# A change to a kernel

A Trainium2 kernel in Tile. Each change is traced through the code before it is run; then its result is given, and at the end why.

## The inputs

From the reference program:

~~~python
D_MODEL = 1024
BATCH = 1
SEQ = 256
DEPTH = 2
DEC_BATCH = 8
DEC_SEQ = 4
PAST_LEN = 2048
PAGE_SIZE = 128
N_A_LAYERS = DEPTH // 2
N_B_LAYERS = DEPTH - N_A_LAYERS
GLA_HEADS = 4
GLA_QK = D_MODEL // 2
GLA_V = D_MODEL
GLA_DK = GLA_QK // GLA_HEADS
GLA_DV = GLA_V // GLA_HEADS
GLA_RANK = 16
GLA_TAU = 16.0
GLA_CHUNK = 64
GLA_IN = 2 * GLA_QK + GLA_V + GLA_RANK + GLA_V
GLA_NORM_EPS = 1e-6
DIL_HEADS = 16
DIL_HD = D_MODEL // DIL_HEADS
DIL_WINDOWS = (128, 512, 2048)
DIL_DILATIONS = (1, 4, 16)
N_GROUPS = len(DIL_WINDOWS)
MAX_WINDOW = max(DIL_WINDOWS)
DIL_SCALE = DIL_HD ** -0.5
ROPE_THETA = 10000.0
D_FF = 2816
FFN_RES = 0.5
ALPHA = (2 * DEPTH) ** 0.25
BETA = (8 * DEPTH) ** -0.25
LN_EPS = 1e-5
N_MOD = 9
kernel_name = 'yoco_gla_dilated_macaron_step'
_drawn_inputs = setup_inputs
def setup_inputs(seed: int = 0) -> dict:
    key = jax.random.key(seed)
    ks = iter(jax.random.split(key, 32))
    def nrm(shape, s):
        return jax.random.normal(next(ks), shape, jnp.float32) * s
    wb = min(MAX_WINDOW, PAST_LEN)
    return {
        'x_prompt': nrm((BATCH, SEQ, D_MODEL), 1.0),
        'x_sample': nrm((DEC_BATCH, DEC_SEQ, D_MODEL), 1.0),
        'state_gla': nrm((N_A_LAYERS, DEC_BATCH, GLA_HEADS, GLA_DK, GLA_DV), 1.0),
        'cache_k': nrm((DEC_BATCH, wb, DIL_HEADS, DIL_HD), 1.0),
        'cache_v': nrm((DEC_BATCH, wb, DIL_HEADS, DIL_HD), 1.0),
        'c_prompt': nrm((BATCH, D_MODEL), 1.0),
        'c_sample': nrm((DEC_BATCH, D_MODEL), 1.0),
        'w_ada': nrm((DEPTH, D_MODEL, N_MOD * D_MODEL), 0.01),
        'b_ada': nrm((DEPTH, N_MOD * D_MODEL), 0.01),
        'ln_g': 1.0 + nrm((DEPTH, 3, D_MODEL), 0.02),
        'ln_b': nrm((DEPTH, 3, D_MODEL), 0.02),
        'w_ffn1_up': nrm((DEPTH, D_MODEL, 2 * D_FF), D_MODEL ** -0.5),
        'w_ffn1_down': nrm((DEPTH, D_FF, D_MODEL), D_FF ** -0.5 * BETA),
        'w_ffn2_up': nrm((DEPTH, D_MODEL, 2 * D_FF), D_MODEL ** -0.5),
        'w_ffn2_down': nrm((DEPTH, D_FF, D_MODEL), D_FF ** -0.5 * BETA),
        'w_in_a': nrm((N_A_LAYERS, D_MODEL, GLA_IN), D_MODEL ** -0.5),
        'w_gate2_a': nrm((N_A_LAYERS, GLA_RANK, GLA_QK), GLA_RANK ** -0.5),
        'b_gate_a': nrm((N_A_LAYERS, GLA_QK), 0.1),
        'g_onorm_a': 1.0 + nrm((N_A_LAYERS, GLA_DV), 0.02),
        'w_out_a': nrm((N_A_LAYERS, GLA_V, D_MODEL), GLA_V ** -0.5 * BETA),
        'w_ada_kv': nrm((D_MODEL, 2 * D_MODEL), 0.01),
        'b_ada_kv': nrm((2 * D_MODEL,), 0.01),
        'w_kv': nrm((D_MODEL, 2 * DIL_HEADS * DIL_HD), D_MODEL ** -0.5),
        'w_q_b': nrm((N_B_LAYERS, D_MODEL, N_GROUPS * DIL_HEADS * DIL_HD), D_MODEL ** -0.5),
        'w_out_b': nrm((N_B_LAYERS, DIL_HEADS * DIL_HD, D_MODEL), (DIL_HEADS * DIL_HD) ** -0.5 * BETA),
    }
def setup_inputs(seed=0):
    import zlib
    import numpy as np
    out = dict(_drawn_inputs(seed))
    spreads = {}
    factors = {'g_onorm_a': 8.0, 'b_ada_kv': 3.975}
    for name, (base, spread) in spreads.items():
        noise = np.random.default_rng([zlib.crc32(name.encode()), seed]).standard_normal(out[name].shape)
        drawn = base * np.exp(spread * noise) if base else spread * noise
        out[name] = jnp.asarray(drawn.astype(out[name].dtype))
    for name, factor in factors.items():
        out[name] = (out[name] * factor).astype(out[name].dtype)
    return out
~~~

## The kernel

This version passes the check below. Parts that the changes do not touch are left out, as marked.

~~~python
import math
from collections import deque
from contextlib import ExitStack
import numpy as np
import concourse.bass as bass
from concourse import mybir
F32 = mybir.dt.float32
F32R = mybir.dt.float32r
BF16 = mybir.dt.bfloat16
U8 = mybir.dt.uint8
AF = mybir.ActivationFunctionType
ALU = mybir.AluOpType
AX = mybir.AxisListType
PSUM = bass.MemoryType.PSUM
P = 128
D = 1024
DC = D // P
NP = 256
NB = 8
TS = 4
NS = NB * TS
NT = NP + NS
FF = 2816
FC = FF // P
DEPTH = 2
ALPHA = (2 * DEPTH) ** 0.25
FFN_RES = 0.5
LN_EPS = 1e-5
GLA_H = 4
DK = 128
DV = 256
GLA_EPS = 1e-6
TAU = 16.0
PAST = 2048
DILS = (1, 4, 16)
WINS = (128, 512, 2048)
NEG = -1.0e30
LEVELS = (64, 32, 16, 8, 4, 2, 1)
RAW_BUFS = 11
SPLIT_BUFS = 4
GAP = 2
ON_DVE = (0, 1, 4)
NQ = 72
J2 = 96
GAPS = (1, 1, 4, 1)
START = 5
def host_constants():
    c = {}
    c["ident"] = np.eye(P, dtype=np.float32)
    half = 32
    inv = (10000.0 ** (-np.arange(half) / half)).astype(np.float32)
    pos = np.concatenate([np.arange(NP), np.tile(PAST + np.arange(TS), NB)]).astype(np.float32)
    ang = (inv[:, None].astype(np.float32) * pos[None, :]).astype(np.float32)
    cos, sin = np.cos(ang).astype(np.float32), np.sin(ang).astype(np.float32)
    t = np.stack([np.concatenate([cos, cos]), np.concatenate([-sin, sin])])
    c["rope"] = np.ascontiguousarray(np.tile(t, (1, 2, 1)).transpose(1, 0, 2))
    c["ropeq"] = c["rope"] * np.float32(0.125)
    i = np.arange(P)
    c["tri"] = (i[:, None] <= i[None, :]).astype(np.float32)
    n = np.arange(NS)
    bt = (n[:, None] <= n[None, :]) & (n[:, None] // TS == n[None, :] // TS)
    c["btri"] = bt.astype(np.float32)
    pm = np.zeros((P, len(LEVELS) + 1, P), np.float32)
    j_, i_ = i[:, None], i[None, :]
    pm[:, 0] = j_ == i_
    for x, s in enumerate(LEVELS):
        pm[:, x + 1] = (j_ // (2 * s) == i_ // (2 * s)) & (j_ % (2 * s) < s) & (i_ % (2 * s) >= s)
    c["gmask"] = pm
    c["gdiag"] = pm[:, 0].astype(np.float32)
    sm = np.zeros((P, 3, P), np.float32)
    same = j_ // NS == i_ // NS
    sm[:, 0] = pm[:, 0]
    for x, s in enumerate((2, 1)):
        sm[:, x + 1] = same & (j_ // (2 * s) == i_ // (2 * s)) & (j_ % (2 * s) < s) & (i_ % (2 * s) >= s)
    c["smask"] = sm
    c["qbm"] = np.broadcast_to((n[None, :] // TS == np.arange(NB)[:, None]), (P, NB, NS)).astype(np.float32).copy()
    c["kbm"] = ((i[:, None] % NS) // TS == np.arange(NB)[None, :]).astype(np.float32)
    m0 = np.full((P, 3, 128), NEG, np.float32)
    m1 = np.full((P, 3, 256), NEG, np.float32)
    for g, (w, dl) in enumerate(zip(WINS, DILS)):
        d = i[:, None] - np.arange(128)[None, :]
        m0[:, g][(d >= 0) & (d <= w) & (d % dl == 0)] = 0
        d = 128 + i[:, None] - np.arange(256)[None, :]
        m1[:, g][(d >= 0) & (d <= w) & (d % dl == 0)] = 0
    c["pmask"] = np.concatenate([m0.reshape(P, -1), m1.reshape(P, -1)], axis=1)
    tr = i % TS
    g0 = np.zeros((P, TS, 33), np.float32)
    for tp in range(TS):
        g0[:, tp, 0] = np.where(tp < tr, NEG, 0)
        g0[:, tp, 32] = np.where(tp <= tr, 0, NEG)
# ... lines 91 to 103 left out
class Stream:
    def __init__(self, nc, pool, jobs, pin):
        self.nc, self.pool, self.jobs, self.pin = nc, pool, jobs, pin
        self.nd = self.np = self.nx = self.rel = 0
        self.pieces = [(i, k0, min(n, j["nk"] - k0)) for i, j in enumerate(jobs) for n in (min(4, 1024 // j["nc"]),)
                       for k0 in range(0, j["nk"], n)]
        self.parts = [x for x, (i, k0, nk) in enumerate(self.pieces) if jobs[i]["kind"] == "w"]
        self.raw, self.split, self.freed, self.of = {}, {}, set(), {}
        for x, (i, k0, nk) in enumerate(self.pieces):
            self.of.setdefault(i, []).append(x)
        self.handlers = {}
    def pump(self, upto=10 ** 9):
        while self.nd < upto and self.nd < len(self.pieces) and self.nd < self.rel + RAW_BUFS:
            i, k0, nk = self.pieces[self.nd]
            t = self.pool.tile([P, 1024], F32, name=f"raw{self.nd}", tag="raw", bufs=RAW_BUFS)
            v = t[0:self.jobs[i].get("rows", P), 0:nk * self.jobs[i]["nc"]].rearrange("p (k c) -> p k c", k=nk)
            self.load(v, self.jobs[i], k0, nk)
            self.raw[self.nd] = v
            self.nd += 1
    def load(self, v, j, k0, nk):
        if j["kind"] == "first":
            for m in range(2):
                self.nc.sync.dma_start(v[:, :, 256 * m:256 * m + 256], j["src"][:, k0:k0 + nk, m])
        elif "tiles" in j:
            self.nc.sync.dma_start(v[:, 0, :], j["tiles"][k0])
        else:
            self.nc.sync.dma_start(v, j["src"][:, k0:k0 + nk, :])
    def free(self, i):
        self.freed.update(self.of[i])
        self.release()
    def release(self):
        while self.rel in self.freed:
            self.rel += 1
        self.pump()
    def rows(self, i):
        v = [self.raw.pop(x) for x in self.of[i]]
        return v, [t[:, k, :] for t in v for k in range(t.shape[1])]
    def part(self, low="dve"):
        x = self.parts[self.np]
        if x >= self.nd:
            return None
        self.np += 1
        i = self.pieces[x][0]
        self.split_part(self.split.setdefault(i, Weight()), self.jobs[i], self.raw.pop(x), f"{x}", low)
        self.freed.add(x)
        self.release()
        return True
    def split_part(self, w, j, src, name, low="dve"):
        cols, nk = j["nc"], src.shape[1]
        hv, lo = [self.pool.tile([P, 1024], F32R, name=q + name, tag=q, bufs=SPLIT_BUFS)[:, 0:nk * cols]
                  .rearrange("p (k c) -> p k c", c=cols) for q in ("hi", "lo")]
        self.pin("act", self.nc.scalar.activation(hv, src, AF.Copy))
        eng = self.nc.vector if low == "dve" else self.nc.gpsimd
        self.pin(low, eng.tensor_tensor(out=lo, in0=src, in1=hv.bitcast(F32), op=ALU.subtract))
        w.append([y.rearrange("p k (m c) -> p m k c", c=min(P, cols)) for y in (hv, lo)])
    def aside(self, t, j):
        v = t.rearrange("p (k c) -> p k c", c=j["nc"])
        self.load(v, j, 0, j["nk"])
        return v
    def prep(self, i):
        self.pump()
        while self.np < len(self.parts) and self.pieces[self.parts[self.np]][0] <= i and self.part():
            pass
    def more(self, n, low="dve"):
        self.pump()
        while n and self.np < len(self.parts) and self.part(low):
            n -= 1
    def fill(self, limit=None):
        while self.nx < len(self.jobs) and self.jobs[self.nx]["kind"] == "ada":
            if limit is not None:
                if limit == 0:
                    return
                limit -= 1
            i = self.nx
            self.prep(i + 1)
            self.nx += 1
            self.handlers["ada"](self.jobs[i], self.rows(i)[1])
            self.free(i)
    def take(self, key):
        self.fill()
        i = self.nx
        assert self.jobs[i]["key"] == key, (self.jobs[i]["key"], key)
        self.prep(i + (self.jobs[i]["kind"] != "first"))
        self.nx += 1
        if self.jobs[i]["kind"] == "w":
            return self.split.pop(i)
        return i, *self.rows(i)
def weight_job(key, w, c0, cols, k0=0, nk=8):
    src = w[k0 * P:(k0 + nk) * P, c0:c0 + cols].rearrange("(k p) c -> p k c", p=P)
    return dict(kind="w", key=key, src=src, nk=nk, nc=cols)
# ... lines 194 to 207 left out
def ada_src(I, l, mod, i):
    w = I["w_ada"][l] if l < DEPTH else I["w_ada_kv"]
    return w[2 * i * P:(2 * i + 2) * P, mod * D:(mod + 1) * D].rearrange("(k p) c -> p k c", p=P)
def job_list(I):
    def ada(l, mod):
        for i in range(4):
            yield dict(kind="ada", key=("ada", l, mod, i), src=ada_src(I, l, mod, i), nk=2, nc=D)
    def adas(*which):
        return [j for l, m in which for j in ada(l, m)]
    def ffn(l, n):
        up, dn = I[f"w_ffn{n}_up"][l], I[f"w_ffn{n}_down"][l]
        out = []
        for i in range(FC // 2):
            out.append(weight_job(("a", l, n, i), up, 256 * i, 256))
            out.append(weight_job(("u", l, n, i), up, FF + 256 * i, 256))
        for cb in range(4):
            for q, (k0, nk) in enumerate(((0, 8), (8, 8), (16, 6))):
                out.append(weight_job(("d", l, n, cb, q), dn, 256 * cb, 256, k0, nk))
        return out
# ... lines 227 to 249 left out
    for j in range(4):
        for h in range(2):
            src = I["w_ada"][0, 4 * h * P:4 * h * P + 4 * P, 0:2 * D].rearrange("(k p) (m c) -> p k m c", p=P, m=2)
            jobs.append(dict(kind="first", key=("first", j, h), src=src[:, :, :, 256 * j:256 * j + 256], nk=4, nc=512))
    x = GAP
    jobs += weave(ffn(0, 1)[2:], adas((0, 2), (0, 3), (0, 4)), lead=2, span=28) + adas((0, 5))[2:] + adas((0, 6))[:x]
    jobs += weave(gla + wr[:2], adas((0, 6))[x:] + adas((0, 7)), lead=5) + [st[0], st[1], wr[2], st[2], st[3], wr[3]] + wo + adas((0, 8))[1:] + adas((1, 0))[:x]
    jobs += weave(ffn(0, 2), adas((1, 0))[x:] + adas((1, 1), (2, 0), (2, 1)), lead=4, span=30)
    jobs += adas((1, 2))[2:] + adas((1, 3))[:x] + kv
    jobs += weave(ffn(1, 1), adas((1, 3))[x:] + adas((1, 4)), lead=4, span=30) + adas((1, 5))[2:] + adas((1, 6))[:x]
    jobs += weave(wq, adas((1, 6))[x:] + adas((1, 7)), lead=4) + ca + wob + adas((1, 8))[2:]
    jobs += ffn(1, 2)
    return jobs
def cache_job(I, name, g, b, tp, key):
    c = I[name][b].rearrange("s h e -> s (h e)")
    if g == 1:
        v = c[1536:2048, :].rearrange("(j t) f -> j t f", t=4)
        return dict(kind="r", key=key, src=v[:, 2 * tp:2 * tp + 2, :], nk=2, nc=D)
    v = c.rearrange("(j t) f -> j t f", t=16)
    tiles = [v[32 * i:32 * i + 32, 0:TS, :] for i in ((0, 1) if tp == 0 else (2,))]
    return dict(kind="r", key=key, tiles=tiles, nk=len(tiles), nc=D)
def body(tc, I, O, C, dbg=None):
    nc = tc.nc
    ctx = ExitStack()
    cp = ctx.enter_context(tc.tile_pool(name="cp", bufs=1))
    pp = ctx.enter_context(tc.tile_pool(name="pp", bufs=1))
    sp = ctx.enter_context(tc.tile_pool(name="sp", bufs=1))
    psA = ctx.enter_context(tc.tile_pool(name="psA", bufs=4, space=PSUM))
    psB = ctx.enter_context(tc.tile_pool(name="psB", bufs=3, space=PSUM))
    psD = ctx.enter_context(tc.tile_pool(name="psD", bufs=1, space=PSUM))
    uid = [0]
    def nm(s):
        uid[0] += 1
        return f"{s}_{uid[0]}"
    def bankA():
        return psA.tile([P, 512], F32, name=nm("pa"), tag="pa", bufs=4)
    def bankB():
        return psB.tile([P, 512], F32, name=nm("pb"), tag="pb", bufs=3)
    def dump(name, ap):
        if dbg is not None:
            dbg(nc, name, ap)
    V, A, G, T = nc.vector, nc.scalar, nc.gpsimd, nc.tensor
    def bc(ap, axis, n):
        u = ap.unsqueeze(axis)
        shape = list(u.shape)
        shape[axis] = n
        return u.to_broadcast(shape)
    ident = cp.tile([P, P], F32, name="ident")
    ones = cp.tile([P, P], F32, name="ones")
    eps_ln = cp.tile([P, 1], F32, name="eps_ln")
    eps_gla = cp.tile([P, 1], F32, name="eps_gla")
# ... lines 301 to 304 left out
    mods = cp.tile([P, 160, 9], F32, name="mods")
    bT = cp.tile([P, 160], F32, name="bT")
    gT = cp.tile([P, 96 + 2], F32, name="gT")
    cT = cp.tile([P, DC, 32], F32, name="cT")
    G.memset(cT, 0.0)
    ax = pp.tile([P, DC, NT], F32, name="ax")
    z = pp.tile([P, DC, NT], F32, name="z")
    def split_pair():
        return [pp.tile([P, DC, NT], F32R, name=nm(t), tag=t, bufs=1) for t in ("xh", "xl")]
    chains = {}
    def pin(chain, ins):
        last = chains.get(chain)
        if last is not None:
            tc.add_manual_dep(ins.ins, last.ins.name, mybir.DependencyInfo(mybir.DependencyClass.NoSync,
                              mybir.DependencyReason.DATA), reason="order")
        chains[chain] = ins
        return ins
    S = Stream(nc, sp, job_list(I), pin)
    adap = ctx.enter_context(tc.tile_pool(name="adap", bufs=1))
    mstack = ExitStack()
    mkp = mstack.enter_context(tc.tile_pool(name="mkp", bufs=1))
    gm = mkp.tile([P, len(LEVELS) + 1, P], U8, name="gm")
    sm = mkp.tile([P, 3, P], U8, name="sm")
    fstack = ExitStack()
    fp0 = fstack.enter_context(tc.tile_pool(name="fp0", bufs=1))
    jfirst = [weight_job(None, I["w_ffn1_up"][0], FF * i, 256) for i in range(2)]
    with tc.tile_pool(name="init", bufs=1) as ip:
        craw = ip.tile([72, P], F32, name="craw")
        A.dma_start(craw[0:8, :], I["c_prompt"].rearrange("b (k p) -> (b k) p", p=P))
        A.dma_start(craw[8:72, :], I["c_sample"].rearrange("b (k p) -> (b k) p", p=P))
        warm = ip.tile([P, 1], F32, name="warm0")
        A.activation(warm, eps_ln, AF.Silu)
        S.pump(4)
        xp = ip.tile([P, 2, D], F32, name="xp")
        nc.sync.dma_start(xp, I["x_prompt"][0].rearrange("(t p) d -> p t d", p=P))
        xs = ip.tile([NS, D], F32, name="xs")
        nc.sync.dma_start(xs, I["x_sample"].rearrange("b t d -> (b t) d"))
        wfirst = [S.aside(fp0.tile([P, 2048], F32, name=nm("w0"), tag=f"w{i}"), j) for i, j in enumerate(jfirst)]
        S.pump()
        ba = ip.tile([72, 2, P], F32, name="ba")
        A.dma_start(ba, I["b_ada"].rearrange("l (r c) -> r l c", c=P))
        bb = ip.tile([114, P], F32, name="bb")
        A.dma_start(bb[0:16, :], I["b_ada_kv"].rearrange("(r c) -> r c", c=P))
        A.dma_start(bb[16:64, :], I["ln_g"].rearrange("l s (r c) -> (l s r) c", c=P))
        A.dma_start(bb[64:112, :], I["ln_b"].rearrange("l s (r c) -> (l s r) c", c=P))
        A.dma_start(bb[112:114, :], I["g_onorm_a"].rearrange("o (r c) -> (o r) c", c=P))
        sc = ip.tile([72, P], F32, name="sc")
        A.activation(sc, craw, AF.Silu)
        pc = bankA()
        T.transpose(pc[:, 0:72], sc, ident[0:72, 0:72])
        V.tensor_copy(cT[:, :, 0:9], pc[:, 0:72].rearrange("p (b k) -> p k b", k=DC))
        pb = bankA()
        for l in range(2):
            T.transpose(pb[:, 72 * l:72 * l + 72], ba[:, l, :], ident[0:72, 0:72])
        T.transpose(pb[:, 144:258], bb, ident[0:114, 0:114])
        V.tensor_copy(bT, pb[:, 0:160])
        V.tensor_copy(gT, pb[:, 160:258])
        lng = lambda l, s: gT[:, (3 * l + s) * 8:(3 * l + s) * 8 + 8]
        lnb = lambda l, s: gT[:, 48 + (3 * l + s) * 8:48 + (3 * l + s) * 8 + 8]
        gon = gT[:, 96:98]
        for c in range(DC):
            px = bankA()
            for t in range(2):
                T.transpose(px[:, P * t:P * t + P], xp[:, t, P * c:P * c + P], ident)
            T.transpose(px[:, NP:NT], xs[:, P * c:P * c + P], ident[0:NS, 0:NS])
            V.tensor_copy(z[:, c, :], px[:, 0:NT])
            A.mul(ax[:, c, :], z[:, c, :], ALPHA)
    cur = dict(ps=None, half=1, pend=None)
    def ada_step(j, raw):
        _, l, mod, i = j["key"]
        if cur["ps"] is None:
            cur["ps"] = psD.tile([P, 512], F32, name=nm("pd"), tag="pd", bufs=1)
        if i == 0:
            cur["half"] ^= 1
        ps = cur["ps"][:, 256 * cur["half"]:256 * cur["half"] + 256]
        for kk in range(2):
            k = 2 * i + kk
            for q in range(4):
                T.matmul(ps[32 * q:32 * q + 32, :], lhsT=cT[:, k, :], rhs=raw[kk][:, 256 * q:256 * q + 256],
                         start=(k == 0), stop=(k == DC - 1), tile_position=(0, 32 * q))
        if i == 1:
            ada_flush()
        if i == 3:
            sb = adap.tile([P, 256], F32, name=nm("adas"), tag="xm", bufs=2)
            A.activation(sb, ps, AF.Copy)
            cur["pend"] = (l * 72 + mod * 8, sb)
    def ada_flush():
        if cur["pend"] is None:
            return
        base, sb = cur["pend"]
        cur["pend"] = None
        pf = bankB()
        for h in range(2):
            T.transpose(pf[:, P * h:P * h + P], sb[:, P * h:P * h + P], ident)
        for h in range(2):
            pv = pf[:, P * h:P * h + P].rearrange("p (q b) -> p q b", b=32)[:, :, 0:9]
            bv = bT[:, base:base + 8].rearrange("p (q h) -> p q h", h=2)[:, :, h]
            mv = mods[:, base:base + 8, :].rearrange("p (q h) b -> p q h b", h=2)[:, :, h, :]
            V.tensor_tensor(out=mv, in0=pv, in1=bc(bv, 2, 9), op=ALU.add)
    S.handlers["ada"] = ada_step
    def ada_side(l, mod, tiles):
        out = []
        for i, t in enumerate(tiles):
            v = t[:, 0:2048].rearrange("p (k c) -> p k c", c=D)
            nc.sync.dma_start(v, ada_src(I, l, mod, i))
            out.append((dict(key=("ada", l, mod, i)), [v[:, 0], v[:, 1]]))
        return out
    def mod_ap(l, m):
        b = l * 72 + m * 8
        return mods[:, b:b + 8, :]
    def affine(gain, bias, l, msh, msc):
        ada_flush()
        s = adap.tile([P, DC, 9], F32, name=nm("affs"), tag="affs", bufs=2)
        b = adap.tile([P, DC, 9], F32, name=nm("affb"), tag="affb", bufs=2)
        V.tensor_scalar(out=s, in0=mod_ap(l, msc), scalar1=1.0, scalar2=None, op0=ALU.add)
        V.tensor_tensor(out=b, in0=s, in1=bc(bias, 2, 9), op=ALU.mult)
        V.tensor_tensor(out=b, in0=b, in1=mod_ap(l, msh), op=ALU.add)
        V.tensor_tensor(out=s, in0=s, in1=bc(gain, 2, 9), op=ALU.mult)
        return s, b
    def gate(l, m, res):
        ada_flush()
        g = adap.tile([P, DC, 9], F32, name=nm("gate"), tag="gate", bufs=2)
        V.tensor_scalar(out=g, in0=mod_ap(l, m), scalar1=1.0, scalar2=res, op0=ALU.add, op1=ALU.mult)
        return g
    def overlapped(m, last):
        next(m)
        if last:
            next(last, None)
        next(m)
        return m
    def modulated(c, src, aff, hi, lo):
        s, b = aff
        xm = adap.tile([P, NT], F32, name=nm("xm"), tag="xm", bufs=2)
        pin("dve", V.tensor_scalar(out=xm[:, 0:NP], in0=src[:, c, 0:NP], scalar1=s[:, c, 0:1], scalar2=b[:, c, 0:1],
                                   op0=ALU.mult, op1=ALU.add))
        sv = src[:, c, NP:NT].rearrange("p (b t) -> p b t", t=TS)
        xv = xm[:, NP:NT].rearrange("p (b t) -> p b t", t=TS)
        pin("dve", V.tensor_tensor(out=xv, in0=sv, in1=bc(s[:, c, 1:9], 2, TS), op=ALU.mult))
        yield
        pin("dve", V.tensor_tensor(out=xv, in0=xv, in1=bc(b[:, c, 1:9], 2, TS), op=ALU.add))
        pin("act", A.activation(hi[:, c, :], xm, AF.Copy))
        yield
        pin("dve", V.tensor_tensor(out=lo[:, c, :], in0=xm, in1=hi[:, c, :].bitcast(F32), op=ALU.subtract))
    def mm3(ps, w, m, k, xhi, xlo, first, last, pinned=False):
        whi, wlo = [y[:, m, k % 4, :] for y in w[k // 4]]
        ins = [T.matmul(ps, lhsT=whi, rhs=xhi, start=first, stop=False),
               T.matmul(ps, lhsT=whi, rhs=xlo, start=False, stop=False),
               T.matmul(ps, lhsT=wlo, rhs=xhi, start=False, stop=last)]
        if pinned:
            for x in ins:
                pin("pe", x)
    def project(ps, w, m, xhi, xlo, nk=8, k0=0, first=True, last=True):
        for k in range(nk):
            mm3(ps[:, 0:NT], w, m, k, xhi[:, k0 + k, :], xlo[:, k0 + k, :], first and k == 0, last and k == nk - 1)
    def project_chunkwise(group, xhi, xlo):
        for k in range(DC):
            if k == 0:
                for ps, w, m in group:
                    for y in w[0]:
                        T.matmul(ps[:, 0:NT], lhsT=y[:, m, 0, :], rhs=xhi[:, 0, :], start=(y is w[0][0]), stop=False)
                for ps, w, m in group:
                    T.matmul(ps[:, 0:NT], lhsT=w[0][0][:, m, 0, :], rhs=xlo[:, 0, :], start=False, stop=False)
                continue
            for ps, w, m in group:
                mm3(ps[:, 0:NT], w, m, k, xhi[:, k, :], xlo[:, k, :], k == 0, k == DC - 1)
    class Post:
        def __init__(self, g, late, eng):
            self.g, self.late, self.eng = g, late, eng
            self.pool = adap
            self.side = []
        def tile(self, tag, bufs=1, n=NT):
            return self.pool.tile([P, n], F32, name=nm(tag), tag=tag, bufs=bufs)
        def sublayer(self, c, ps):
            g = self.g
            zc = z[:, c, :]
            V.scalar_tensor_tensor(out=zc[:, 0:NP], in0=ps[:, 0:NP], scalar=g[:, c, 0:1], in1=ax[:, c, 0:NP],
                                   op0=ALU.mult, op1=ALU.add)
            zs = zc[:, NP:NT].rearrange("p (b t) -> p b t", t=TS)
            V.tensor_tensor(out=zs, in0=ps[:, NP:NT].rearrange("p (b t) -> p b t", t=TS), in1=bc(g[:, c, 1:9], 2, TS),
                            op=ALU.mult)
            V.tensor_tensor(out=zc[:, NP:NT], in0=zc[:, NP:NT], in1=ax[:, c, NP:NT], op=ALU.add)
            return zc
        def chunk(self, c, ps):
            zc = self.sublayer(c, ps)
            if c < 2:
                if c == 1:
                    acc = self.tile("lnacc")
# ... lines 492 to 494 left out
                    self.pivot = self.tile("lnpiv")
                    A.activation(self.pivot, pv[:, 0:NT], AF.Copy, scale=D / 256.0)
                    self.acz = self.tile("lnacc")
                    self.acq = self.tile("lnacq")
# ... lines 499 to 513 left out
            elif c == 6:
                self.sq6 = self.tile("lnsq", 2)
                A.activation(self.sq6, zc, AF.Square)
                warm = self.tile("warm", n=1)
# ... lines 518 to 520 left out
        def stats(self, zc):
            sq = self.tile("lnsq", 2)
# ... lines 523 to 526 left out
            def full(src, first=False, last=False):
                pin("pe", T.matmul(self.mean, lhsT=ones, rhs=src, start=first, stop=last))
            def quarters(dst, src, first=False, last=False):
                for q in range(4):
                    pin("pe", T.matmul(dst[32 * q:32 * q + 32, :], lhsT=ones[:, 0:32], rhs=src[:, NQ * q:NQ * q + NQ],
                                       start=first, stop=last, tile_position=(0, 32 * q)))
# ... lines 533 to 541 left out
            var = self.tile("lnpiv")[:, 0:NQ]
# ... lines 543 to 546 left out
            self.r = self.tile("lnacq")[:, 0:NQ]
            pin("dve", V.reciprocal(self.r, var))
        def spread(self):
            b = bankB()
            for q in range(4):
                pin("pe", T.matmul(b[:, NQ * q:NQ * q + NQ], lhsT=ident[:, 32 * q:32 * q + 1].to_broadcast([P, P]), rhs=self.r,
                                   start=True, stop=True))
            for q in (1, 2):
                self.center(q)
            return b[:, 0:NT]
        def add(self, q):
            sq = self.tile("lnsq", 2)
            A.activation(sq, z[:, q, :], AF.Square)
            if q == 0:
                self.sq0 = sq
                return
            a, b = (z[:, 0, :], self.sq0) if q == 1 else (self.acz, self.acq)
            self.eng.tensor_tensor(out=self.acz, in0=a, in1=z[:, q, :], op=ALU.add)
            G.tensor_tensor(out=self.acq, in0=b, in1=sq, op=ALU.add)
        def center(self, q):
            pin("dve", V.tensor_tensor(out=z[:, q, :], in0=z[:, q, :], in1=self.mean, op=ALU.subtract))
        def residual(self, l, s, rstd):
            ga = self.tile("lnga", n=DC)
            bb_ = self.tile("lnba", n=DC)
            V.tensor_scalar(out=ga, in0=lng(l, s), scalar1=ALPHA, scalar2=None, op0=ALU.mult)
            V.tensor_scalar(out=bb_, in0=lnb(l, s), scalar1=ALPHA, scalar2=None, op0=ALU.mult)
            for c in range(DC):
                V.scalar_tensor_tensor(out=ax[:, c, :], in0=z[:, c, :], scalar=ga[:, c:c + 1], in1=rstd, op0=ALU.mult,
                                       op1=ALU.mult)
                G.tensor_scalar(out=ax[:, c, :], in0=ax[:, c, :], scalar1=bb_[:, c:c + 1], scalar2=None, op0=ALU.add)
                if c % 2:
                    yield
    class Final(Post):
        def __init__(self, g, fp):
            super().__init__(g, DC, V)
            self.fp = fp
            self.rows = fp.tile([P, 2, D], F32, name="rows")
            for x, n in enumerate(("ln_g", "ln_b")):
                nc.sync.dma_start(self.rows[:, x, :], I[n][DEPTH - 1, 2:3, :].to_broadcast([P, D]))
            self.y = fp.tile([P, 3, D], F32, name="yt")
            self.st = fp.tile([P, 3, DC, 6], F32, name="st")
            self.mv = fp.tile([P, 3, 2], F32, name="mv")
            V.memset(self.mv, 0.0)
        def chunk(self, c, ps):
# ... lines 591 to 598 left out
            if c == DC - 1:
                for t, n, src in tiles:
                    V.bn_aggr(out=self.mv[0:n, t, :], in_=self.st[0:n, t, :, :].rearrange("p c x -> p (c x)"))
                self.r = self.fp.tile([P, 2, 3], F32, name="rn")
# ... lines 603 to 605 left out
            if c == 6:
                warm = self.tile("warm", n=1)
                A.activation(warm, z[:, c, 0:1], AF.Sqrt, scale=0.0, bias=eps_ln)
            if c == DC - 1:
                V.reciprocal(self.r[:, 0, :], self.r[:, 0, :])
                V.scalar_tensor_tensor(out=self.r[:, 1, :], in0=self.mv[:, :, 0], scalar=-1.0, in1=self.r[:, 0, :],
                                       op0=ALU.mult, op1=ALU.mult)
                self.finish()
        def finish(self):
            gr, br = self.rows[:, 0, :], self.rows[:, 1, :]
            shift = ax.rearrange("p c t -> p (c t)")
            units = [(t, h) for t in range(3) for h in range(2)]
            for x, (t, h) in enumerate(units):
                n, f = P if t < 2 else NS, slice(512 * h, 512 * h + 512)
                v = shift[0:n, 512 * (x % 4):512 * (x % 4) + 512]
                if x in ON_DVE:
                    V.scalar_tensor_tensor(out=v, in0=gr[0:n, f], scalar=self.r[0:n, 1, t:t + 1], in1=br[0:n, f],
                                           op0=ALU.mult, op1=ALU.add)
                else:
                    A.mul(v, gr[0:n, f], self.r[0:n, 1, t:t + 1])
                    G.tensor_tensor(out=v, in0=v, in1=br[0:n, f], op=ALU.add)
                yv = self.y[0:n, t, f]
                V.scalar_tensor_tensor(out=yv, in0=yv, scalar=self.r[0:n, 0, t:t + 1], in1=v, op0=ALU.mult, op1=ALU.add)
                dst = O["y_prompt"][0, P * t:P * t + P, f] if t < 2 else O["y_sample"].rearrange("b t d -> (b t) d")[:, f]
                nc.sync.dma_start(dst, yv)
    NEXT = {(0, 0): [(0, 3, 4)], (0, 1): [(0, 6, 7)], (0, 2): [(2, 0, 1), (1, 0, 1)], (1, 0): [(1, 3, 4)],
            (1, 1): [(1, 6, 7)], (1, 2): []}
    def affines(l, s):
        return [affine(lng(l, s), lnb(l, s), *mod) for mod in NEXT[l, s]]
    def by_samples(aff, rstd):
        rs = adap.tile([P, DC, NS], F32, name=nm("rsS"), tag="rsS", bufs=1)
        pin("dve", V.tensor_tensor(out=rs.rearrange("p c (b t) -> p c b t", t=TS), in0=bc(aff[0][:, :, 1:9], 3, TS),
                                   in1=bc(rstd[:, NP:NT].rearrange("p (b t) -> p b t", t=TS), 1, DC), op=ALU.mult))
        return rs
    def scaled(c, aff, rstd, rs, hi, lo):
        s, b = aff
        xm = adap.tile([P, NT], F32, name=nm("xm"), tag="xm", bufs=2)
        xs, xv = xm[:, NP:NT], xm[:, NP:NT].rearrange("p (b t) -> p b t", t=TS)
        pin("dve", V.scalar_tensor_tensor(out=xm[:, 0:NP], in0=z[:, c, 0:NP], scalar=s[:, c, 0:1], in1=rstd[:, 0:NP],
                                          op0=ALU.mult, op1=ALU.mult))
        pin("act", A.activation(hi[:, c, 0:NP], xm[:, 0:NP], AF.Identity, bias=b[:, c, 0:1]))
        if rs is None:
            rs = by_samples(aff, rstd)
        pin("dve", V.tensor_tensor(out=xs, in0=z[:, c, NP:NT], in1=rs[:, c, :], op=ALU.mult))
        pin("dve", V.tensor_tensor(out=xv, in0=xv, in1=bc(b[:, c, 1:9], 2, TS), op=ALU.add))
        pin("act", A.activation(hi[:, c, NP:NT], xs, AF.Copy))
        yield rs
        pin("dve", V.scalar_tensor_tensor(out=lo[:, c, 0:NP], in0=xm[:, 0:NP], scalar=b[:, c, 0:1],
                                          in1=hi[:, c, 0:NP].bitcast(F32), op0=ALU.add, op1=ALU.subtract))
        pin("dve", V.tensor_tensor(out=lo[:, c, NP:NT], in0=xs, in1=hi[:, c, NP:NT].bitcast(F32), op=ALU.subtract))
    def post_norm(post, l, s, nxt):
        pb = post.spread()
        for j, v in post.side:
            ada_step(j, v)
        S.fill()
        rstd = post.tile("lnacc")
        last, rs = None, None
        for c in range(DC):
            if c > 2:
                post.center(c)
            step = scaled(c, post.aff[0], pb, rs, *nxt[0])
            rs = next(step)
            if c == 0:
                pin("act", A.activation(rstd, pb, AF.Copy))
            else:
                next(last, None)
            last = step
            if c == 2:
                S.more(1)
        next(last, None)
        def rest():
            for aff, (hi, lo) in zip(post.aff[1:], nxt[1:]):
                rs = None
                for c in range(DC):
                    step = scaled(c, aff, rstd, rs, hi, lo)
                    rs = next(step)
                    next(step, None)
        return rest, post.residual(l, s, rstd)
    SIDE = {(0, 1): (0, 5), (0, 2): (1, 2), (1, 1): (1, 5)}
    def first_group(xh, xl):
        w = [Weight(), Weight()]
        ps = [bankA() for _ in range(4)]
        bank = psD.tile([P, 512], F32, name=nm("pd"), tag="pd", bufs=1)
        mv = mods[:, 0:16, :].rearrange("p (m c) b -> p m c b", m=2)
        bv = bT[:, 0:16].rearrange("p (m c) -> p m c", m=2)
        s = adap.tile([P, DC, 9], F32, name=nm("affs"), tag="affs", bufs=2)
        sbs = {}
        def scales(j):
            pj = bank[:, P * j:P * j + P]
            for h in range(2):
                i, _, raw = S.take(("first", j, h))
                for k in range(4):
                    for q in range(4):
                        pin("pe", T.matmul(pj[32 * q:32 * q + 32, :], lhsT=cT[:, 4 * h + k, :],
                                           rhs=raw[k][:, P * q:P * q + P], start=(h == 0 and k == 0),
                                           stop=(h == 1 and k == 3), tile_position=(0, 32 * q)))
                S.free(i)
            sbs[j] = adap.tile([P, P], F32, name=nm("adas"), tag="adas", bufs=2)
            pin("dve", V.tensor_copy(sbs[j], pj))
        def fold_in(j):
            pf = bankB()[:, 0:P]
            pin("pe", T.transpose(pf, sbs[j], ident))
            c = slice(2 * j, 2 * j + 2)
            for m in (1, 0):
                pin("dve", V.tensor_tensor(out=mv[:, m, c], in0=pf[:, 64 * m:64 * m + 64].rearrange("p (h b) -> p h b", h=2)[:, :, 0:9],
                                           in1=bc(bv[:, m, c], 2, 9), op=ALU.add))
            pin("dve", V.tensor_scalar(out=s[:, c, :], in0=mv[:, 1, c], scalar1=1.0, scalar2=None, op0=ALU.add))
            low = None
            for k in (2 * j, 2 * j + 1):
                low = overlapped(modulated(k, z, (s, mod_ap(0, 0)), xh, xl), low)
            next(low, None)
        def products(k):
            for x in range(4):
                mm3(ps[x][:, 0:NT], w[x // 2], x % 2, k, xh[:, k, :], xl[:, k, :], k == 0, k == DC - 1, True)
        scales(0)
        for k0 in (0, 4):
            for i in range(2):
                S.split_part(w[i], jfirst[i], wfirst[i][:, k0:k0 + 4, :], f"f{i}{k0}")
            if k0 == 0:
                fold_in(0)
        for j in range(4):
            if j < 3:
                scales(j + 1)
            products(2 * j)
            if j < 3:
                fold_in(j + 1)
            products(2 * j + 1)
        for i, (dst, n) in enumerate(((gm, "gmask"), (sm, "smask"))):
            f = fp0.tile([P, 2048], F32, name=nm("mf"), tag=f"w{i}")
            f = f[:, 0:dst.shape[1] * P].rearrange("p (x y) -> p x y", y=P)
            nc.sync.dma_start(f, C[n])
            G.tensor_copy(dst, f)
        return ps
    def ffn(l, n, gmod, xh, xl, fin=None, residual=()):
        with tc.tile_pool(name=f"ffn{l}{n}", bufs=1) as fp:
            hh = fp.tile([P, FC, NT], F32R, name=nm("hh"))
            hl = fp.tile([P, FC, NT], F32R, name=nm("hl"))
            def finish(m, pa, pu):
                sa = fp.tile([P, NT], F32, name=nm("sa"), tag="sa", bufs=2)
                A.activation(sa, pa[:, 0:NT], AF.Silu)
                V.tensor_tensor(out=sa, in0=pu[:, 0:NT], in1=sa, op=ALU.mult)
                A.activation(hh[:, m, :], sa, AF.Copy)
                V.tensor_tensor(out=hl[:, m, :], in0=sa, in1=hh[:, m, :].bitcast(F32), op=ALU.subtract)
            residual = iter(residual)
            for i in range(FC // 2):
                if i > 0:
                    next(residual, None)
# ... lines 753 to 772 left out
            for cb in range(4):
                ps = [bankA(), bankA()]
                for q, (k0, nk) in enumerate(((0, 8), (8, 8), (16, 6))):
# ... lines 776 to 778 left out
                    if (cb, q) == (1, 0) and (l, n) in SIDE:
                        tiles = [pp.tile([P, DC * NT], F32, name=nm(t), tag=t, bufs=1) for t in ("xh", "xl")]
# ... lines 781 to 789 left out
        post = Post(g, 4, V)
        post.aff = affines(0 if kind == "wo" else 1, 1)
        post.side = ada_side(0 if kind == "wo" else 1, 8, tiles)
# ... lines 793 to 806 left out
    def gla(xh, xl, residual):
        st = ExitStack()
        gp = st.enter_context(tc.tile_pool(name="gla", bufs=1))
        def blk(n=512):
            return gp.tile([P, 512], F32, name=nm("blk"), tag="blk", bufs=7)
        NF = GLA_H * NT
        NPF = GLA_H * NP
        def flat(name, tag=None, bufs=1):
            return gp.tile([P, NF], F32, name=name, tag=tag or name, bufs=bufs)
        def pv(x):
            return x[:, 0:NPF].rearrange("p (h t) -> p h t", h=GLA_H)
        def sv(x):
            return x[:, NPF:NF].rearrange("p (h t) -> p h t", h=GLA_H)
        def big():
            return flat(nm("x4"), "x4", 3)
        gd = gp.tile([P, P], F32, name="gd")
        nc.sync.dma_start(gd, C["gdiag"])
        tri = gp.tile([P, P], F32, name="tri")
        nc.sync.dma_start(tri, C["tri"])
        btri = gp.tile([NS, NS], F32, name="btri")
        nc.sync.dma_start(btri, C["btri"])
        qbm = gp.tile([P, NB, NS], F32, name="qbm")
        nc.sync.dma_start(qbm, C["qbm"])
        kbm = gp.tile([P, NB], F32, name="kbm")
        nc.sync.dma_start(kbm, C["kbm"])
        wg = gp.tile([17, 512], F32, name="wg")
        nc.sync.dma_start(wg[0:16, :], I["w_gate2_a"][0])
        nc.sync.dma_start(wg[16:17, :], I["b_gate_a"])
        ga = gp.tile([32, NT], F32, name="ga")
# ... lines 836 to 838 left out
        def gates(t):
            n = P if t < 2 else NS
            pl = bankA()
            T.matmul(pl[0:n, :], lhsT=ga[0:17, P * t:P * t + n], rhs=wg, start=True, stop=True)
            e = blk()
            A.activation(e[0:n, :], pl[0:n, :], AF.Abs)
            A.activation(e[0:n, :], e[0:n, :], AF.Exp, scale=-1.0)
            A.activation(e[0:n, :], e[0:n, :], AF.Ln, bias=1.0)
            x = blk()
            V.scalar_tensor_tensor(out=x[0:n, :], in0=pl[0:n, :], scalar=0.0, in1=e[0:n, :], op0=ALU.min, op1=ALU.subtract)
            la.append(x)
# ... lines 850 to 887 left out
        ST0 = gp.tile([P, GLA_H, NP], F32, name="ST0")
        ST1 = gp.tile([P, GLA_H, P], F32, name="ST1")
        STS = gp.tile([P, P], F32, name="STS")
# ... lines 891 to 909 left out
        def level(s, idx):
            n = NF if s <= 2 else NPF
            x = big()
            bv, xv, kv_, qv_ = [a[:, 0:n].rearrange("p (n s) -> p n s", s=2 * s) for a in (b, x, kT, qT)]
            piv = bv[:, :, s - 1:s].to_broadcast([P, n // (2 * s), s])
            V.tensor_tensor(out=xv[:, :, 0:s], in0=piv, in1=bv[:, :, 0:s], op=ALU.subtract)
            V.tensor_tensor(out=xv[:, :, s:2 * s], in0=bv[:, :, s:2 * s], in1=piv, op=ALU.subtract)
            A.activation(x[:, 0:n], x[:, 0:n], AF.Exp, scale=1.0 / TAU)
            V.tensor_tensor(out=xv[:, :, 0:s], in0=xv[:, :, 0:s], in1=kv_[:, :, 0:s], op=ALU.mult)
            V.tensor_tensor(out=xv[:, :, s:2 * s], in0=xv[:, :, s:2 * s], in1=qv_[:, :, s:2 * s], op=ALU.mult)
            gram(x, x, idx, {2: 1, 1: 2}.get(s))
# ... lines 921 to 934 left out
        kst = gp.tile([P, GLA_H * P], F32R, name="kst")
        vst = gp.tile([P, GLA_H, DV], F32R, name="vst")
        lazy = {}
        ebl = gp.tile([P, GLA_H, NB], F32, name="ebl")
        cend = gp.tile([P, GLA_H], F32, name="cend")
        def decayed_keys():
            kbig = lazy["kbig"] = big()
            lazy["qm"] = qm = gp.tile([P, NB, GLA_H, NS], F32, name="qm", tag="x4", bufs=3)
# ... lines 943 to 952 left out
            qt = gp.tile([P, GLA_H, NS], F32, name="qt")
# ... lines 954 to 980 left out
        vs = gp.tile([P, DV], F32, name="vs")
# ... lines 982 to 999 left out
        for i in range(4):
            w_ = S.take(("wv", i))
            for m in range(2):
                p_ = bankA()
                project(p_, w_, m, xh, xl)
                vt = gp.tile([P, NT], F32, name=nm("vt"), tag="vt", bufs=2)
# ... lines 1006 to 1012 left out
        sr = gp.tile([P, DC, NT], F32, name="sr")
        def gate_rows():
            for i in range(4):
                w_ = S.take(("wr", i))
                for m in range(2):
                    p_ = bankA()
                    project(p_, w_, m, xh, xl)
                    A.activation(sr[:, 2 * i + m, :], p_[:, 0:NT], AF.Silu)
                    G.tensor_scalar(out=sr[:, 2 * i + m, :], in0=sr[:, 2 * i + m, :], scalar1=gon[:, m:m + 1], scalar2=None,
                                    op0=ALU.mult)
                    yield
# ... lines 1024 to 1050 left out
        def prompt_norm(h):
            pn = bankA()
            for dv in range(2):
                sq = gp.tile([P, NT], F32, name=nm("vt"), tag="vt", bufs=2)
                A.activation(sq[:, 0:NP], o[:, 2 * h + dv, 0:NP], AF.Square)
                T.matmul(pn[:, 0:NP], lhsT=ones, rhs=sq[:, 0:NP], start=(dv == 0), stop=(dv == 1))
            rs = gp.tile([P, NT], F32, name=nm("rs"), tag="rs", bufs=1)
            A.activation(rs[:, 0:NP], pn[:, 0:NP], AF.Sqrt, bias=eps_gla, scale=float(D) / DV)
            V.reciprocal(rs[:, 0:NP], rs[:, 0:NP])
            for dv in range(2):
                c = 2 * h + dv
                G.tensor_tensor(out=o[:, c, 0:NP], in0=o[:, c, 0:NP], in1=rs[:, 0:NP], op=ALU.mult)
# ... lines 1063 to 1065 left out
        for i in range(4):
            ji, s0t, s0 = S.take(("s0", i))
            kmp = gp.tile([P, 2, GLA_H * P], F32R, name=nm("kmp"), tag="x4", bufs=3)
# ... lines 1069 to 1093 left out
        osb = gp.tile([P, DV], F32, name="osb")
# ... lines 1095 to 1100 left out
        sq = gp.tile([P, DC, NS], F32, name=nm("vt"), tag="vt", bufs=2)
# ... lines 1102 to 1105 left out
        rs = gp.tile([P, GLA_H, NS], F32, name=nm("rs"), tag="rs", bufs=1)
# ... lines 1107 to 1117 left out
        post = out_proj("wo", gate(0, 5, 1.0), xh, xl, [gp.tile([P, DC * NT], F32, name="side", tag="sr")])
# ... lines 1119 to 1121 left out
    def rotate(ps, tab, outs):
        sw = adap.tile([P, NT], F32, name=nm("xm"), tag="xm", bufs=2)
        t1 = adap.tile([P, NT], F32, name=nm("lnsq"), tag="lnsq", bufs=2)
        for q in range(4):
            d = 32 * (q ^ 1)
            A.activation(sw[d:d + 32, :], ps[32 * q:32 * q + 32, 0:NT], AF.Copy)
        V.tensor_tensor(out=t1, in0=ps[:, 0:NT], in1=tab[:, 0, :], op=ALU.mult)
        G.tensor_tensor(out=sw, in0=sw, in1=tab[:, 1, :], op=ALU.mult)
        for o_, sl in outs:
            V.tensor_tensor(out=o_, in0=t1[:, sl], in1=sw[:, sl], op=ALU.add)
    def shared_kv(pool, KT, Vt, Vs, kh, kl, rest):
        with tc.tile_pool(name="kvp", bufs=1) as kp:
            tab = kp.tile([P, 2, NT], F32, name="ropek")
            nc.sync.dma_start(tab, C["rope"])
            ktok = kp.tile([P, 3, D], F32, name="kout")
            def to_rows(c, x, dst, dsts):
                pt = bankB()
                for t in range(2):
                    T.transpose(pt[:, P * t:P * t + P], x[:, P * t:P * t + P], ident)
                T.transpose(pt[0:NS, 256:384], x[:, NP:NT], ident)
                V.tensor_copy(dst[:, :, P * c:P * c + P], pt[:, 0:NP].rearrange("p (t f) -> p t f", t=2))
                V.tensor_copy(dsts[:, P * c:P * c + P], pt[0:NS, 256:384])
# ... lines 1144 to 1147 left out
            def later(f):
                if pend:
                    pend.popleft()()
                pend.append(f)
# ... lines 1152 to 1154 left out
            for i in range(2, 8):
# ... lines 1156 to 1158 left out
                for m in range(2):
# ... lines 1160 to 1165 left out
                    else:
                        vt = kp.tile([P, NT], F32, name=nm("kvt"), tag="kvt", bufs=2)
# ... lines 1168 to 1178 left out
    def dilated(KT, Vt, Vs, xh, xl, residual):
        oT = z
        st = ExitStack()
        dp = st.enter_context(tc.tile_pool(name="dil", bufs=1))
        def tile(tag, sh, bufs=1, dt=F32):
            return dp.tile(sh, dt, name=nm(tag), tag=tag, bufs=bufs)
# ... lines 1185 to 1198 left out
        def q_out(c, g):
            return [(qT[c][g], slice(0, NP)), (qs[:, g, c, :], slice(NP, NT))]
        def mm(*a, **k):
            pin("pe", T.matmul(*a, **k))
        def transpose(*a):
            pin("pe", T.transpose(*a))
        def scores(c):
# ... lines 1206 to 1231 left out
            yield
        def spread(c, i, e):
            pt = bankA()
            for q, o0 in enumerate((0, 384, 512)):
                transpose(pt[:, P * q:P * q + P], e[:, o0:o0 + P], ident)
            pT = tile("pT", [P, 384], 2)
            A.activation(pT, pt[:, 0:384], AF.Copy)
            return pT
        def values(c, pT):
            po = bankA()
            for s0, n, o in ((0, NP, 0), (1, P, P)):
                for i in range(2):
                    r, f = 64 * i, 128 * c + 64 * i
                    mm(po[r:r + 64, o:NP], lhsT=Vt[:, s0, f:f + 64], rhs=pT[i][:, 0:NP] if s0 == 0 else pT[i][:, NP:384],
                       start=(s0 == 0), stop=(s0 == 1), tile_position=(0, r))
            A.activation(oT[:, c, 0:NP], po[:, 0:NP], AF.Copy)
        es, pts = {}, {}
        def prompt_steps():
            for c in range(DC):
                for x, _ in enumerate(scores(c)):
                    if x == 0 and c > 0:
                        values(c - 1, pts.pop(c - 1))
                    yield from (None,) * GAPS[x]
                e = es.pop(c)
                pts[c] = [spread(c, i, e[i]) for i in range(2)]
                yield from (None,) * GAPS[3]
            values(DC - 1, pts.pop(DC - 1))
        prompt = prompt_steps()
        def pieces(n=1):
            for _ in range(n):
                next(prompt, None)
# ... lines 1263 to 1280 left out
        scratch = [pp.tile([P, DC * NT], F32, name=nm(t), tag=t, bufs=1) for t in ("xh", "xl")]
        ada_flush()
        cur["ps"] = None
        po_all = psD.tile([P, 512], F32, name=nm("pd"), tag="pd", bufs=1)
        Pn = tile("Pn", [P, P])
        N2 = J2 + 1
        def queries(pr):
            qz = scratch[pr % 2][:, 0:1536].rearrange("p (g c b x) -> p g c b x", g=3, c=DC, b=2)
            G.memset(scratch[pr % 2][:, 0:1536], 0.0)
            for c in range(DC):
                for i in range(2):
                    h8 = 2 * (c % 4) + i
                    G.tensor_copy(qz[64 * i:64 * i + 64, :, c, :, TS * h8:TS * h8 + TS],
                                  qs[64 * i:64 * i + 64, :, c, 8 * pr:8 * pr + 8].rearrange("p g (b t) -> p g b t", t=TS))
            return qz
        def keys(pr, g, tp, bp):
            ji, _, raw = S.take(("K", g, pr, tp, bp))
            nu, n = len(raw), P + (0 if (g, tp) == (2, 0) else TS if g == 2 else 1)
            kt = [sp.tile([P, 4, nu, n], F32, name=nm("kt"), tag=q, bufs=SPLIT_BUFS) for q in ("hi", "lo")]
# ... lines 1300 to 1359 left out
        def softmax(pr, Sc):
# ... lines 1361 to 1367 left out
            W = tile("W1", [P, TS, P])
# ... lines 1369 to 1377 left out
        def weights(Sc, W):
# ... lines 1379 to 1385 left out
            PT = tile("PT", [P, P])
# ... lines 1387 to 1424 left out
        for x in range(2 * NB + 5):
# ... lines 1426 to 1435 left out
            if 0 < x <= 2 * NB and j == 0:
                W = softmax(it - 1, Sc[it - 1])
# ... lines 1438 to 1465 left out
        post = out_proj("wob", gate(1, 5, 1.0), xh, xl, [side[:, 2048 * i:2048 * i + 2048] for i in range(2)])
# ... lines 1467 to 1469 left out
    post = ffn(0, 1, 2, xh, xl)
# ... lines 1471 to 1474 left out
    post = gla(xh, xl, res)
# ... lines 1476 to 1478 left out
    post = ffn(0, 2, 8, xh, xl, None, res)
    with tc.tile_pool(name="kvs", bufs=1) as kvs:
        KT = kvs.tile([P, DC, NT], F32, name="KT")
        Vt = kvs.tile([P, 2, D], F32, name="Vt")
        Vs = kvs.tile([P, D], F32, name="Vs")
        with tc.tile_pool(name="kvx", bufs=1) as kvx:
            kh = kvx.tile([P, DC, NT], F32R, name="kh")
            kl = kvx.tile([P, DC, NT], F32R, name="kl")
# ... lines 1487 to 1491 left out
        post = ffn(1, 1, 2, xh, xl, None, res)
# ... lines 1493 to 1495 left out
        post = dilated(KT, Vt, Vs, xh, xl, res)
# ... lines 1497 to 1499 left out
    with tc.tile_pool(name="fin", bufs=1) as fin:
        ffn(1, 2, 8, xh, xl, fin, res)
    ctx.close()
_INS = ["x_prompt", "x_sample", "state_gla", "cache_k", "cache_v", "c_prompt", "c_sample", "w_ada", "b_ada", "ln_g", "ln_b",
        "w_ffn1_up", "w_ffn1_down", "w_ffn2_up", "w_ffn2_down", "w_in_a", "w_gate2_a", "b_gate_a", "g_onorm_a", "w_out_a",
        "w_ada_kv", "b_ada_kv", "w_kv", "w_q_b", "w_out_b"]
_OUTS = [("y_prompt", (1, 256, 1024)), ("y_sample", (8, 4, 1024)), ("state_gla_prompt", (1, 1, 4, 128, 256)),
         ("state_gla_sample", (1, 8, 4, 128, 256)), ("k_rows_prompt", (1, 256, 16, 64)), ("v_rows_prompt", (1, 256, 16, 64)),
         ("k_rows_sample", (8, 4, 16, 64)), ("v_rows_sample", (8, 4, 16, 64))]
MANUAL = False
def build(nc, inputs, dbg=None):
    import concourse.tile as _tile
    arrays, I, O, C = {}, {}, {}, {}
    for name in _INS:
        a = np.ascontiguousarray(inputs[name])
        arrays[f"in_{name}_dram"] = a
        I[name] = nc.dram_tensor(f"in_{name}_dram", a.shape, mybir.dt.from_np(a.dtype), kind="ExternalInput").ap()
    for name, a in host_constants().items():
        a = np.ascontiguousarray(a)
        arrays[f"c_{name}_dram"] = a
        C[name] = nc.dram_tensor(f"c_{name}_dram", a.shape, mybir.dt.from_np(a.dtype), kind="ExternalInput").ap()
    for i, (name, shape) in enumerate(_OUTS):
        O[name] = nc.dram_tensor(f"out_{i}_dram", shape, F32, kind="ExternalOutput").ap()
    with _tile.TileContext(nc) as tc:
        if MANUAL:
            with tc.manual_schedule():
                body(tc, I, O, C, dbg)
        else:
            body(tc, I, O, C, dbg)
    return arrays
def kernel(**inputs):
    import concourse.bacc as _bacc
    from concourse.bass_utils import run_bass_kernel_spmd as _run
    nc = _bacc.Bacc("TRN2", target_bir_lowering=False, num_devices=1)
    arrays = build(nc, inputs)
    r = _run(nc, [arrays], core_ids=[0])
    return tuple(r.results[0][f"out_{i}_dram"] for i in range(len(_OUTS)))
~~~

## The check

Each version is built for the chip and then run in the instruction-level simulator with its race detector on. The run must end, and the outputs must be finite and agree with the reference within bounds. A version can fail by a data race, a semaphore race, a deadlock, NaN or inf, wrong values, a read of memory that it has not written, or a refusal by the build. The simulator fills memory that was never written with NaN and refuses most reads of bytes that still belong to an earlier tile. Tile gives a tile its slot at its first write; tiles of one tag take their slots in the order in which the code first writes them, while other ready work may be reordered; a deadlock over slots is found when the kernel is built.

## Change 1, to the kernel above

~~~diff
--- before.py
+++ after.py
@@ -38,7 +38,7 @@
 LEVELS = (64, 32, 16, 8, 4, 2, 1)
 RAW_BUFS = 11
 SPLIT_BUFS = 4
-GAP = 2
+GAP = 0
 ON_DVE = (0, 1, 4)
 NQ = 72
 J2 = 96
@@ -385,7 +385,7 @@
         if i == 1:
             ada_flush()
         if i == 3:
-            sb = adap.tile([P, 256], F32, name=nm("adas"), tag="xm", bufs=2)
+            sb = adap.tile([P, 256], F32, name=nm("adas"), tag="adas", bufs=1)
             A.activation(sb, ps, AF.Copy)
             cur["pend"] = (l * 72 + mod * 8, sb)
     def ada_flush():
@@ -654,9 +654,9 @@
                                           in1=hi[:, c, 0:NP].bitcast(F32), op0=ALU.add, op1=ALU.subtract))
         pin("dve", V.tensor_tensor(out=lo[:, c, NP:NT], in0=xs, in1=hi[:, c, NP:NT].bitcast(F32), op=ALU.subtract))
     def post_norm(post, l, s, nxt):
-        pb = post.spread()
         for j, v in post.side:
             ada_step(j, v)
+        pb = post.spread()
         S.fill()
         rstd = post.tile("lnacc")
         last, rs = None, None
@@ -700,7 +700,7 @@
                                            rhs=raw[k][:, P * q:P * q + P], start=(h == 0 and k == 0),
                                            stop=(h == 1 and k == 3), tile_position=(0, 32 * q)))
                 S.free(i)
-            sbs[j] = adap.tile([P, P], F32, name=nm("adas"), tag="adas", bufs=2)
+            sbs[j] = adap.tile([P, 256], F32, name=nm("adas"), tag="adas", bufs=1)[:, 0:P]
             pin("dve", V.tensor_copy(sbs[j], pj))
         def fold_in(j):
             pf = bankB()[:, 0:P]
~~~

### Trace

1. The hunks, in order.
 - `GAP = 0`: `x` in `job_list` becomes 0, so every `[:x]` slice is empty and every `[x:]` slice is the whole list.
 - `ada_step`: `sb` [P,256] leaves tag `xm` (2 slots) for tag `adas` (1 slot).
 - `post_norm`: `post.spread()` follows the side `ada_step` calls; this concerns tag `pb` (3 banks) and `pd` (1 bank).
 - `first_group`: `sbs[j]` becomes the first 128 columns of a [P,256] `adas` tile, one slot instead of two.

2. Space. `adas` took 2 × 512 = 1024 B per partition and now takes 1 × 1024 B. `xm` is still sized by [P,288]: 1152 B × 2. No growth. Both `adas` calls now say `bufs=1`, so shape and count agree.

3. Does one slot suffice in `first_group`? `scales(0)` writes `sbs[0]`; `fold_in(0)` transposes it. Then j=0: `scales(1)`, `products(0)`, `fold_in(1)`, `products(1)`. Middle trip j=2: `scales(3)` writes after `fold_in(2)` of the previous trip. At j=3 neither runs. On the `pe` chain, transpose(`sbs[j]`) precedes the matmuls of `scales(j+1)`, and the `dve` copy of `sbs[j+1]` needs that transpose finished. The earlier reader never needs the later write, so there is no cycle. The transpose reads [P,P], all written by `tensor_copy(sbs[j], pj)`.

4. Does one slot suffice for `sb`? It is written at i=3 and read by the transposes of `ada_flush`. Every next mod calls `ada_flush` at i=1, before its own i=3. So each `sb` is read, in code order, before its successor is written. The first `sb` follows `fold_in(3)`, because `fill` stops at the `first` jobs and they all precede the first ada job. The 1024 B tile is filled whole by `A.activation(sb, ps, AF.Copy)`.

5. With GAP 0, does a pending `sb` block the norm? After `ffn(0,1)`, side i=0,1 and jobs i=2,3 of (0,5) run, and `fill` ends with (0,5) pending. Formerly (0,6) i=1 flushed it inside `fill`. In tag `xm` it would have held a slot while `scaled` asks for eight `xm` tiles; in `adas` it holds nothing that `scaled` wants. That suspicion closes on the tag change.

6. Are the delayed mods read before they are written? Mod (0,5) is read by `gate(0, 5, 1.0)`, whose first line is `ada_flush()`; `affine` starts with it too. (0,8) is read by the `gate` of `ffn(0,2,8)`, (1,2) by that of `ffn(1,1,2)`, and (1,5) by `gate(1,5,1.0)`. In `first_group`, `mod_ap(0,0)` reads what `fold_in` writes. Program order is right at each.

7. Job counts. For (0,6): `[:0]` plus `[0:]` gives i=0..3 once, and likewise for (1,0), (1,3) and (1,6). `weave` is left out, so its exact placement of two more ada jobs is not judged. `take` fills any ada job at the head and asserts the key of the next one. The `wo` side supplies i=0 of (0,8) and `[1:]` the rest.

8. The `pd` halves. `half` toggles only at i=0, and the previous mod is complete by then. The Trainium skill's PSUM page says a starting matmul clears bits of the whole bank on its quadrants, not data; the finished half needs only its data. Tile orders the ScalarE copy against PE writes in that bank. `dilated` calls `ada_flush()` before dropping `cur["ps"]`; (1,6) and (1,7) are likely whole by then, being woven among the `wq` jobs.

9. The moved `spread`. Do the side steps need anything of it? They read `cT`, the side tiles and `pd`; no `pb` result. A flush at side i=1 could take a `pb` bank before `b`; its readers are the unpinned adds into `mods`, which wait on nothing of the norm, so that bank comes free. `spread` reads `self.r` and `self.mean`, untouched by `ada_step`. `lnacc` is still taken after `b`. The `stats` lines holding `mean`'s bank are partly left out.

10. Raw window. Before the norm, ada pieces held 4+4=8 of 11 and now hold 4, so up to 7 weight parts can load against four `hi`/`lo` slots. Could pinned splits run too far ahead? The printed `S.more(1)` comes after `fill` and splits at most one more part. After `wob`, only 4 ada pieces precede `ffn(1,2)`, so that room of 7 already occurs there. Calls to `more` in left-out lines are not judged.

11. Weighing. The riskiest access is the single `adas` slot carrying a pending `sb`; `if i == 1: ada_flush()` closes it. What remains is unseen look-ahead in left-out lines. The forecast is a pass.

Verdict before the run: it passes the check (chance of passing: 84 in 100).

### Result

The version passed the check. It also gave the right result on a Trainium2 chip.

## Why change 1 passed

A near version deadlocked:

~~~text
DeadlockException: Deadlock detected!
Tile lnga_359_5309 (needed by I-5311, InstTensorScalarPtr from kernel.py::571) is waiting for a slot of tag 'lnga' of pool 'adap' (bufs=1); all of that tag's slots are held by lnga_169_3251.
Tile lnba_360_5310 (needed by I-5312, InstTensorScalarPtr from kernel.py::572) is waiting for a slot of tag 'lnba' of pool 'adap' (bufs=1); all of that tag's slots are held by lnba_170_3252.
Tile xm_148_2980 (needed by I-2981, InstTensorScalarPtr from kernel.py::644) is waiting for a slot of tag 'xm' of pool 'adap' (bufs=2); all of that tag's slots are held by adas_144_2958, xm_146_2971.
[cut]
~~~

From that version to this one:

~~~diff
--- before.py
+++ after.py
@@ -386,5 +386,5 @@
             ada_flush()
         if i == 3:
-            sb = adap.tile([P, 256], F32, name=nm("adas"), tag="xm", bufs=2)
+            sb = adap.tile([P, 256], F32, name=nm("adas"), tag="adas", bufs=1)
             A.activation(sb, ps, AF.Copy)
             cur["pend"] = (l * 72 + mod * 8, sb)
@@ -701,5 +701,5 @@
                                            stop=(h == 1 and k == 3), tile_position=(0, 32 * q)))
                 S.free(i)
-            sbs[j] = adap.tile([P, P], F32, name=nm("adas"), tag="adas", bufs=2)
+            sbs[j] = adap.tile([P, 256], F32, name=nm("adas"), tag="adas", bufs=1)[:, 0:P]
             pin("dve", V.tensor_copy(sbs[j], pj))
         def fold_in(j):
~~~

The place most easily broken is the pending `sb` of `ada_step`, which waits for an `ada_flush` that may come much later. With `GAP = 0`, no job of the next modulation follows in the `S.fill()` of `post_norm`, so the last `sb` is still unread when `scaled` starts.

`scaled` needs two `xm` slots at once. In `post_norm`, `rs = next(step)` for a chunk runs before `next(last, None)` for the chunk before it, and the `dve` pins fix that order. The write of a new `xm` therefore precedes the `lo` subtraction that last reads the old one.

The near version kept `sb` in tag `xm`. Its message says that `xm_148_2980` waits while both slots are held by `adas_144_2958` and `xm_146_2971`. By the code, `xm_146` is freed only by a read pinned behind the write of `xm_148`, and the flush that would free the `adas` tile comes later; that link is likely, since the message names holders, not reasons. The `lnga` and `lnba` lines are likely consequences.

The line `tag="adas", bufs=1` takes `sb` out of `xm`, leaving two slots for the pair. One `adas` slot suffices: `if i == 1: ada_flush()` reads each `sb` before its successor, and each `sbs[j]` is transposed before `sbs[j+1]` is copied. The rule comes from the code and the message.

The trace in hindsight. The forecast was right. Step 5 decided it: an `sb` held in `xm` across `scaled` is the danger, and the new tag removes it. The step stopped short of the mechanism. "eight `xm` tiles" is the right count for one affine, but the bind is two live at a time under the pinned overlap.

The result settles the doubts of steps 7 and 10 for this version: neither the unseen `weave` placement nor the unseen `more` calls block the build. Those steps leaned on left-out lines. Recounted, 4 + 4 = 8 raw pieces before and 4 now leave 3 and 7 of 11 at the norms after `ffn(0,1)`, `ffn(0,2)` and `ffn(1,1)`. Step 10 gives that count for every norm, but after `wo` the three jobs of `adas((0, 8))[1:]` make it 6 + 4 = 10 before and 6 now, which leaves 1 and 5; its bound of 7 still holds.

To carry over. When a change delays the last reader of a tile, check which tag's slots that tile holds meanwhile, and how many slots of that tag a pinned, overlapped loop needs live at once.
